# A change to a kernel

A Trainium2 kernel in Tile for eight cores. Each change is traced through the code before it is run; then its result is given, and at the end why.

## The inputs

From the reference program:

~~~python
D_MODEL = 1024
BATCH = 1
SEQ = 1024
DEPTH = 2
N_HEADS = 16
N_KV_HEADS = 4
HEAD_DIM = 64
GROUP = N_HEADS // N_KV_HEADS
ATTN_WIDTH = N_HEADS * HEAD_DIM
KV_WIDTH = N_KV_HEADS * HEAD_DIM
WINDOW = 128
BLOCK = 128
ATTN_IN = 2 * ATTN_WIDTH + 2 * KV_WIDTH
POOL_WIDTH = D_MODEL
POOL_WINDOWS = (2, 4, 8, 16)
N_POOL_GROUPS = len(POOL_WINDOWS)
POOL_GC = POOL_WIDTH // N_POOL_GROUPS
POOL_IN = 2 * POOL_WIDTH
N_MIXERS = 2
N_A = (DEPTH + 1) // 2
N_B = DEPTH // 2
EPS = 1e-6
DEPTH_2 = 1
GRID_W = 64
N_META = 16
NA_HEADS = 8
NA_HEAD_DIM = 64
NA_WIDTH = NA_HEADS * NA_HEAD_DIM
NA_WIN_H = 8
NA_WIN_W = 16
HG_HEADS = 4
HG_DK = 128
HG_DV = 128
HG_KDIM = HG_HEADS * HG_DK
HG_VDIM = HG_HEADS * HG_DV
HG_CHUNK = 16
D_FF = 4 * D_MODEL
IN_SPLIT = (NA_WIDTH, NA_WIDTH, NA_WIDTH,
            HG_KDIM, HG_KDIM, HG_KDIM, HG_VDIM, HG_VDIM,
            D_MODEL, D_MODEL)
IN_COLS = sum(IN_SPLIT)
_drawn_inputs = setup_float32
def setup_float32(seed=0):
    out = dict(first_inputs(seed))
    for name, value in second_inputs(seed + 1).items():
        if name != "x":
            out[name + "_2"] = value
    return out
def setup_float32(seed=0):
    import zlib
    import numpy as np
    out = dict(_drawn_inputs(seed))
    spreads = {}
    factors = {'attn_sinks': 8.0, 'hg_norm_2': 3.246, 'na_rpb_2': 8.0, 'hg_lb_logits_2': 3.477}
    for name, (base, spread) in spreads.items():
        noise = np.random.default_rng([zlib.crc32(name.encode()), seed]).standard_normal(out[name].shape)
        drawn = base * np.exp(spread * noise) if base else spread * noise
        out[name] = __import__('jax').numpy.asarray(drawn.astype(out[name].dtype))
    for name, factor in factors.items():
        out[name] = (out[name] * factor).astype(out[name].dtype)
    return out
def setup_inputs():
    return {k: jnp.asarray(v).astype(jnp.bfloat16) for k, v in setup_float32(0).items()}
~~~

## The kernel

This version passes the check below. Parts that the changes do not touch are left out, as marked.

~~~python
import ml_dtypes
import numpy as np
import concourse.bass as bass
import concourse.tile as tile
from concourse import mybir
from concourse.kernels.custom_comms.mesh import (
    tile_mesh_allgather_device,
    tile_mesh_alltoall_device,
)
from concourse.kernels.custom_comms.operand import get_peer_info
from concourse.libnrt import (
    TRN2_NUM_CORES_PER_NODE,
    PhysicalAddress,
    logical_to_physical_core_id,
)
BF = mybir.dt.bfloat16
F32 = mybir.dt.float32
U16 = mybir.dt.uint16
ACT = mybir.ActivationFunctionType
ALU = mybir.AluOpType
AX = mybir.AxisListType
G = [list(range(8))]
EPS = 1e-6
NEG = -1e30
NRING = 10
T2 = 17
T4 = 9
LEVELS = (1, 2, 4, 8, 16, 32, 64)
def input_shard_spec():
    return {}
# ... lines 31 to 44 left out
    halo = np.zeros((8, 128, 4, 16), np.float32)
# ... lines 46 to 80 left out
    par = np.zeros((8, 128, 2), np.float32)
# ... lines 82 to 85 left out
def kernel(tc, ins, outs):
    nc = tc.nc
    v, s, pe, gp, sy = nc.vector, nc.scalar, nc.tensor, nc.gpsimd, nc.sync
    C = {k: nc.inline_tensor(a, name="cst_" + k) for k, a in _consts().items()}
    pid = nc.partition_id()
    lo, hi = slice(0, 64), slice(64, 128)
    import contextlib
    with contextlib.ExitStack() as ctx:
        P = lambda name, bufs: ctx.enter_context(tc.sbuf_pool(name=name, bufs=bufs))
# ... lines 95 to 97 left out
        sp = P("small", 3)
        psum = ctx.enter_context(tc.psum_pool(name="psum", bufs=6))
        psumt = ctx.enter_context(tc.psum_pool(name="psumt", bufs=2))
        dpool = ctx.enter_context(tc.tile_pool(name="dram", bufs=1, space=bass.MemoryType.DRAM))
        ctx.enter_context(nc.allow_non_contiguous_dma(reason="per-core columns and small tables"))
        ctx.enter_context(tc.manual_schedule())
        def mm_bank():
            return psum.tile([128, 512], F32, name="mm", tag="mm")
        def tr_bank():
            return psumt.tile([128, 1024], BF, name="tr", tag="tr")
        def t2(name, shape=(128, 8, 128), dt=BF):
            return ap.tile(list(shape), dt, name=name, tag="t2", bufs=T2)
        def t4(name, shape=(128, 1024), dt=F32):
            return ap.tile(list(shape), dt, name=name, tag="t4", bufs=T4)
        def wtile():
            return wp.tile([128, 8, 512], BF, name="w", tag="w")
        def kpn(src, p=128):
            return src.rearrange("(k p) n -> p k n", p=p)
        def wload(src, c0, n=512):
            t = wtile()
            sy.dma_start(out=t[:, :, :n], in_=kpn(src[:, c0 : c0 + n]))
            return t
        X = ins["x"][0]
# ... lines 121 to 123 left out
        zeros = cp.tile([128, 128], BF, name="zeros")
        v.memset(zeros[:], 0.0)
        def keep_warm(n):
            b = mm_bank()
            for _ in range(n):
                pe.matmul(b[:].rearrange("p (a n) -> p a n", a=4), zeros[:], zeros[:, None, :].to_broadcast([128, 4, 128]), start=True, stop=True, skip_group_check=True)
        mhalf = cp.tile([128, 4], F32, name="mhalf")
        gp.memset(mhalf[:], -0.5)
        warm = cp.tile([128, 4], F32, name="warm")
        s.activation(warm[:], mhalf[:], ACT.Tanh)
        ident = cp.tile([128, 128], BF, name="ident")
        s.dma_start(out=ident[:], in_=C["ident"][:])
        rows = cp.tile([44, 128], BF, name="rows")
        s.dma_start(out=rows[0:16], in_=ins["norm_g"][:].rearrange("i (k p) -> (i k) p", p=128))
        zt = ap.tile([23, 64], BF, name="zt")
        gp.memset(zt[:], 0.0)
        s.dma_start(out=zt[4:19, 17:48], in_=ins["na_rpb_2"][0, bass.ds(pid, 1)].rearrange("o a b -> (o a) b"))
        swa = cp.tile([128, 512], BF, name="swa")
# ... lines 142 to 145 left out
        parity = cp.tile([128, 2], F32, name="parity")
        s.dma_start(out=parity[:], in_=C["par"][bass.ds(pid, 1)].rearrange("o p n -> (o p) n"))
        CT = dpool.tile([3, 16, 23, 32], BF, name="CT")
        def row_load(i, vec):
            n = 4 if i == 5 else 8
            sy.dma_start(out=rows[8 * i : 8 * i + n], in_=vec.rearrange("(k p) -> k p", p=128))
        W1 = ins["attn_w_in"][0]
        W2 = ins["pool_w_in"][0]
        WI = ins["w_in_2"][0]
        w_q = [wload(W1, 0)]
        w_kv = wload(W1, 1024)
        sink = cp.tile([128, 16], BF, name="sink")
        sy.dma_start(out=sink[:], in_=ins["attn_sinks"][0:1, :].partition_broadcast(128).rearrange("p o n -> p (o n)"))
        w_q.append(wload(W1, 512))
        row_load(2, ins["pool_scale"][0])
        row_load(3, ins["norm_mix_2"][0])
        w_z = [wload(W1, 1536), wload(W1, 2048)]
        row_load(4, ins["norm_mlp_2"][0])
        row_load(5, ins["hg_norm_2"][0])
        w_o1 = [wload(ins["attn_w_out"][0], 0), wload(ins["attn_w_out"][0], 512)]
        bands = cp.tile([128, 4, 128], BF, name="bands")
        sy.dma_start(out=bands[:], in_=C["bands"][bass.ds(pid, 1)].rearrange("o p g n -> (o p) g n"))
        halo = cp.tile([128, 4, 16], BF, name="halo")
        sy.dma_start(out=halo[:], in_=C["halo"][bass.ds(pid, 1)].rearrange("o p g n -> (o p) g n"))
        w_u = [wload(W2, 0), wload(W2, 512)]
        meta = t2("meta", (16, 1024))
        sy.dma_start(out=meta[:], in_=ins["meta_tokens_2"][:])
        lbl = ap.tile([128, 2], BF, name="lbl")
# ... lines 174 to 181 left out
        fg = cp.tile([128, 1024], BF, name="fg")
        sy.dma_start(out=fg[:], in_=ins["final_g"][:].partition_broadcast(128))
        w_o2 = [wload(ins["pool_w_out"][0], 0), wload(ins["pool_w_out"][0], 512)]
        nab = cp.tile([128, 6, 384], BF, name="nab")
        def bias_rows(hh):
            for rl in range(8):
                d0 = 4 + rl - 4 * hh
                gp.dma_start(
                    out=nab[rl * 16 : rl * 16 + 16, hh * 3 : hh * 3 + 3, :].rearrange("p c (a b) -> p c a b", a=12),
                    in_=CT[:, :, d0 : d0 + 12, :].rearrange("c p a b -> p c a b"),
                )
        gT = cp.tile([128, 44], F32, name="gT")
        gcol = {}
        def put_gcol(r0, r1, names):
            tb = tr_bank()
            pe.transpose(tb[:, 0:r1], rows[0:r1], ident[0:r1, 0:r1])
            v.tensor_copy(gT[:, r0:r1], tb[:, r0:r1])
            for i, name in enumerate(names):
                gcol[name] = gT[:, r0 + 8 * i : r0 + 8 * i + (4 if name == "hg" else 8)]
        def sq(parts, n=128, eng="s"):
            ss = sp.tile([128, 2], F32, name="ss", tag="ss", bufs=4)
            for i, a in enumerate(parts):
                junk = sp.tile([128, 1024], BF, name="junk", tag="junk", bufs=1)
                w = a.shape[-1]
                if eng == "s":
                    s.activation(junk[:n, 0:w], a, ACT.Square, scale=1.0 / 32, accum_out=ss[:n, i : i + 1])
                else:
                    v.scalar_tensor_tensor(junk[:n, 0:w], a, 1.0 / 1024, a, ALU.mult, ALU.mult, accum_out=ss[:n, i : i + 1])
            return ss
        def rstd(ss, n=128, parts=2):
            if parts == 1:
                v.tensor_scalar(ss[:n, 0:1], ss[:n, 0:1], EPS, None, ALU.add)
            else:
                v.tensor_scalar(ss[:n, 0:1], ss[:n, 0:1], ss[:n, 1:2], EPS, ALU.add, ALU.add)
            if parts == 3:
                v.tensor_tensor(ss[:n, 0:1], ss[:n, 0:1], ss[:n, 2:3], ALU.add)
            r = sp.tile([128, 1], F32, name="r", tag="r", bufs=4)
            gp.tensor_tensor(r[:n], ss[:n, 0:1], mhalf[:n, 0:1], ALU.pow)
            return r
        halves = [slice(0, 512), slice(512, 1024)]
        def to_T(src, r, gname, out3, n=128, split=True):
            h = scaled(src, r, n, split)
            transposed(h, gname, out3, n)
        def scaled(src, r, n=128, split=True):
            h = sp.tile([128, 1024], BF, name="h", tag="h", bufs=2)
            v.tensor_scalar(h[:n, halves[0]], src[:, halves[0]], r[:n], None, ALU.mult)
            if split:
                s.activation(h[:n, halves[1]], src[:, halves[1]], ACT.Copy, scale=r[:n])
            else:
                v.tensor_scalar(h[:n, halves[1]], src[:, halves[1]], r[:n], None, ALU.mult)
            return h
        def transposed(h, gname, out3, n=128):
            tbs = [tr_bank(), tr_bank()]
            for k in range(8):
                pe.transpose(tbs[k // 4][:, (k % 4) * n : (k % 4) * n + n], h[:n, k * 128 : (k + 1) * 128], ident[:n, :n])
            for i in range(2 if n < 128 else 1):
                v.tensor_tensor(
                    out3[:, 4 * i : 4 * i + 4], tbs[i][:, 0 : 4 * n].rearrange("p (k n) -> p k n", k=4),
                    gcol[gname][:, 4 * i : 4 * i + 4, None].to_broadcast([128, 4, n]), ALU.mult,
                )
            if n == 128:
                for k in range(4):
                    s.activation(out3[:, 4 + k], tbs[1][:, k * n : k * n + n], ACT.Copy, scale=gcol[gname][:, 4 + k : 5 + k])
        def silu2(dst, src, n=512):
            th = sp.tile([128, 512], F32, name="th", tag="th", bufs=2)
            s.activation(th[:, :n], src, ACT.Tanh, scale=0.5)
            v.scalar_tensor_tensor(dst, th[:, :n], 1.0, src, ALU.add, ALU.mult)
        hT = t4("hT", (128, 8, 256), BF)
        def square(src, dst):
            junk = sp.tile([128, 1024], BF, name="junk", tag="junk", bufs=1)
            s.activation(junk[:, 0 : src.shape[-1]], src, ACT.Square, scale=1.0 / 32, accum_out=dst)
        def sq2(x):
            ss = sp.tile([128, 2], F32, name="ss", tag="ss", bufs=4)
            square(x[:, halves[0]], ss[:, 0:1])
            junk2 = sp.tile([128, 512], F32, name="junk2", tag="th", bufs=2)
            v.scalar_tensor_tensor(junk2[:], x[:, halves[1]], 1.0 / 1024, x[:, halves[1]], ALU.mult, ALU.mult, accum_out=ss[:, 1:2])
            return ss
        ss_own = sq2(x_own)
# ... lines 260 to 262 left out
        for cv in range(3):
            zs = zt[:]
            s.dma_start(
                out=CT[cv].rearrange("c d b -> d c b"),
                in_=bass.AP(zs.tensor, zs.offset + 1 + 8 * cv, [list(zs.ap[0]), [1, 16], [1, 32]]),
            )
        keep_warm(22)
        put_gcol(0, 16, ["n0", "n1"])
        to_T(x_own[:], r_own, "n0", hT[:, :, 128:256], split=False)
        to_T(x_prev[:], r_prev, "n0", hT[:, :, 0:128], split=False)
        bias_rows(0)
        qT, szT, yT = t2("qT"), t2("szT"), t2("yT")
        flat = lambda t: t.rearrange("p j n -> p (j n)")
        def proj_T(w, hx):
            b = mm_bank()
            for j in range(4):
                for k in range(8):
                    pe.matmul(b[:, j * 128 : j * 128 + 128], w[:, k, j * 128 : j * 128 + 128], hx[:, k, :], start=k == 0, stop=k == 7)
            return b
        hO = hT[:, :, 128:256]
        def q_evac(c, b):
            s.activation(flat(qT[:, 4 * c : 4 * c + 4, :]), b[:], ACT.Copy, scale=0.125)
        nsink = cp.tile([128, 16], F32, name="nsink")
        v.tensor_scalar(nsink[:], sink[:], -1.0, None, ALU.mult)
        st = {}
        def att_m(u):
            c, two = divmod(u, 2)
            ll = slice(64 * two, 64 * two + 64)
            nm = sp.tile([128, 4], F32, name="nm", tag="nm")
            hs = nsink[:].rearrange("p (c j t) -> p c t j", c=2, t=2)[:, c, two]
            banks = []
            for jp in range(2):
                sb_ = mm_bank()
                pe.matmul(sb_[:], ident[:], swa[:], start=True, stop=False, skip_group_check=True)
                for ji in range(2):
                    j = 2 * jp + ji
                    pe.matmul(
                        sb_[:, ji * 256 : ji * 256 + 256], qT[ll, 4 * c + j, :], kTs[c][ll, j // 2, :],
                        start=False, stop=True, skip_group_check=True,
                    )
                v.tensor_reduce(nm[:, 2 * jp : 2 * jp + 2], sb_[:].rearrange("p (t n) -> p t n", t=2), AX.X, ALU.max, negate=True)
                banks.append(sb_)
            v.tensor_tensor(nm[:], nm[:], hs, ALU.min)
            es = sp.tile([128, 4], F32, name="es", tag="es")
            v.tensor_tensor(es[:], nm[:], hs, ALU.subtract)
            st[u] = banks, nm, es
        def att_e(u):
            banks, nm, es = st[u]
            pr = sp.tile([128, 4, 256], BF, name="pr", tag="pr", bufs=2)
            den = sp.tile([128, 4], F32, name="den", tag="den")
            for i in range(4):
                s.activation(pr[:, i], banks[i // 2][:, (i % 2) * 256 : (i % 2) * 256 + 256], ACT.Exp, bias=nm[:, i : i + 1], accum_out=den[:, i : i + 1])
            s.activation(es[:], es[:], ACT.Exp)
            st[u] = pr, den, es
        def att_n(u):
            pr, den, es = st[u]
            v.tensor_tensor(den[:], den[:], es[:], ALU.add)
            rd = sp.tile([128, 4], F32, name="rd", tag="rd")
            v.reciprocal(rd[:], den[:])
            for j in range(4):
                v.tensor_scalar(pr[:, j], pr[:, j], rd[:, j : j + 1], None, ALU.mult)
        def att_t(u):
            pr = st[u][0]
            tb = tr_bank()
            for j in range(4):
                for b in range(2):
                    pe.transpose(tb[:, (2 * j + b) * 128 : (2 * j + b) * 128 + 128], pr[:, j, b * 128 : b * 128 + 128], ident[:])
            pts = sp.tile([128, 1024], BF, name="pts", tag="pts", bufs=2)
            v.tensor_copy(pts[:], tb[:])
            st[u] = pts
        def att_o(u):
            c, two = divmod(u, 2)
            pts = st[u]
            if two == 0:
                st["ob"] = mm_bank()
            ob = st["ob"]
            for j in range(4):
                kv = (4 * c + j) // 2
                for b in range(2):
                    o = (2 * j + b) * 128
                    pe.matmul(
                        ob[64 * two : 64 * two + 64, j * 128 : j * 128 + 128], vt[:, b, kv * 64 : kv * 64 + 64], pts[:, o : o + 128],
                        start=b == 0, stop=b == 1, skip_group_check=True,
                    )
        def att_y(c):
            v.scalar_tensor_tensor(flat(yT[:, 4 * c : 4 * c + 4, :]), st["ob"][:], 0.5, flat(szT[:, 4 * c : 4 * c + 4, :]), ALU.mult, ALU.mult)
        qb = proj_T(w_q[0], hO)
        kTs = [ap.tile([128, 2, 256], BF, name=f"kT{i}", tag="t2", bufs=T2) for i in range(2)]
        for c in range(2):
            kb = mm_bank()
            for k in range(8):
                pe.matmul(kb[:, 0:256], w_kv[:, k, c * 128 : c * 128 + 128], hT[:, k, :], start=k == 0, stop=k == 7)
            cpy = (s.copy, v.tensor_copy)[c]
            for par, src in enumerate((lo, hi)):
                cpy(kTs[c][lo, par], kb[src, 0:256])
                cpy(kTs[c][hi, par], kb[src, 0:256])
        q_evac(0, qb)
        att_m(0)
        att_m(1)
        qb = proj_T(w_q[1], hO)
        att_e(0)
        att_n(0)
        v.tensor_scalar(flat(qT[:, 4:8, :]), qb[:], 0.125, None, ALU.mult)
        att_t(0)
        att_e(1)
        att_m(2)
        att_n(1)
        att_m(3)
        vt = t2("vt", (128, 2, 256))
        vb = mm_bank()
        for b in range(2):
            for k in range(8):
                pe.matmul(vb[:, b * 256 : b * 256 + 256], hT[:, k, b * 128 : b * 128 + 128], w_kv[:, k, 256:512], start=k == 0, stop=k == 7)
        v.tensor_copy(vt[:].rearrange("p c n -> p (c n)"), vb[:])
        att_o(0)
        att_e(2)
        att_t(1)
        zb0 = proj_T(w_z[0], hO)
        att_e(3)
        att_o(1)
        att_n(2)
        silu2(flat(szT[:, 0:4, :]), zb0[:])
        att_t(2)
        zb1 = proj_T(w_z[1], hO)
        att_y(0)
        att_n(3)
        att_o(2)
        silu2(flat(szT[:, 4:8, :]), zb1[:])
        put_gcol(16, 44, ["ps", "nx", "nm", "hg"])
        PC = [(0, slice(0, 512)), (1, slice(512, 768)), (1, slice(768, 1024))]
        def cols_mm(xT, w, ks, banks, i):
            n, cs = PC[i]
            o = slice(cs.start - 512 * n, cs.stop - 512 * n)
            for k in ks:
                pe.matmul(banks[i][:, o], xT[:, k, :], w[n][:, k, o], start=k == 0, stop=k == 7)
            return i, cs, banks[i][:, o]
        def first_half(xT, w):
            banks = [mm_bank() for _ in PC]
            for i in range(3):
                cols_mm(xT, w, range(4), banks, i)
            return banks
        def second_half(xT, w, banks):
            for i in range(3):
                yield cols_mm(xT, w, range(4, 8), banks, i)
        att_t(3)
        x1_banks = [mm_bank() for _ in PC]
        cols_mm(yT, w_o1, range(4), x1_banks, 0)
        att_o(3)
        att_y(1)
        for i in (1, 2):
            cols_mm(yT, w_o1, range(4), x1_banks, i)
        x1 = t4("x1")
        ss_x1 = sp.tile([128, 4], F32, name="ss_x1", tag="ss1")
        for i, cs, b in second_half(yT, w_o1, x1_banks):
            v.tensor_tensor(x1[:, cs], b, x_own[:, cs], ALU.add)
            square(x1[:, cs], ss_x1[:, i : i + 1])
        keep_warm(12)
        h1T = t2("h1T")
        to_T(x1[:], rstd(ss_x1, parts=3), "n1", h1T[:])
        h_meta = scaled(meta[:], rstd(sq([meta[:]], n=16), n=16, parts=1), 16, split=False)
        lb = ap.tile([128, 4], F32, name="lb")
        v.tensor_tensor(lb[:, 3:4], lbl[:, 1:2], lbl[:, 0:1], ALU.subtract)
        v.tensor_scalar(lb[:, 3:4], lb[:, 3:4], 80.0, None, ALU.min)
        s.activation(lb[:, 3:4], lb[:, 3:4], ACT.Exp)
        v.tensor_scalar(lb[:, 1:2], lb[:, 3:4], 1.0, None, ALU.add)
        v.reciprocal(lb[:, 0:1], lb[:, 1:2])
        v.tensor_scalar(lb[:, 1:2], lb[:, 0:1], lb[:, 3:4], 0.5, ALU.mult, ALU.mult)
        v.tensor_tensor(lb[:, 2:3], lb[:, 0:1], lb[:, 1:2], ALU.add)
        v.tensor_scalar(lb[:, 3:4], lb[:, 1:2], -1.0, None, ALU.mult)
        u = t2("u", (128, 1024))
        for n in range(2):
            b = mm_bank()
            for k in range(8):
                pe.matmul(b[:], h1T[:, k, :], w_u[n][:, k, :], start=k == 0, stop=k == 7)
            (s.copy, v.tensor_copy)[n](u[:, halves[n]], b[:])
        amT = ap.tile([128, 8, 16], BF, name="amT")
        uh = t2("uh", (128, 1024))
        with tc.collective(replica_groups=G, shared_outs=[uh[:]], sems=1) as cc:
            cc.remote_dma_broadcast_einops(uh[:], u[112:128, :], remote_sem=cc.sems[0], repeat="R p f -> S (R p) f")
            halo_trig = cc.last_trigger
            cc.wait_inc(cc.sems[0], 16, acquire=[uh[:]])
        def after(d, trigger):
            tc.add_manual_dep(
                d.ins, trigger.ins.name,
                mybir.DependencyInfo(mybir.DependencyClass.Sync, mybir.DependencyReason.DATA),
                reason="the gather goes first",
            )
        wtp = ap.tile([128, 8, 768], BF, name="wtp", tag="t12", bufs=1)
        for dst, src, n in (
            (128, 2048, 64), (192, 2560, 64),
            (256, 1536, 64), (320, 1024, 64),
            (0, 0, 64), (64, 512, 64),
        ):
            d = sy.dma_start(out=wtp[:, :, dst : dst + n], in_=kpn(WI[:, bass.ds(pid * 64 + src, n)]))
            after(d, halo_trig)
        sy.dma_start(out=wtp[:, :, 384:512], in_=kpn(WI[:, bass.ds((pid // 2) * 128 + 3072, 128)]))
# ... lines 459 to 464 left out
        jrev = cp.tile([128, 128], BF, name="jrev")
        sy.dma_start(out=jrev[:], in_=C["jrev"][:])
        lvl = cp.tile([128, 11, 32], U16, name="lvl")
        sy.dma_start(out=lvl[:], in_=C["lvl"][:])
        nfg = cp.tile([128, 1024], BF, name="nfg")
        sy.dma_start(out=nfg[:], in_=ins["norm_final_2"][:].partition_broadcast(128))
        bias_rows(1)
        szs = t2("szs")
        pT = t2("pT")
        for c in range(2):
            spz = t2("spz", (128, 4, 128))
            zb = proj_T(w_pz[c], h1T)
            if c == 0:
                pb, hb = [mm_bank(), mm_bank()], mm_bank()
                pb4 = [t[:].rearrange("p (c n) -> p c n", c=4) for t in pb]
                hb8 = hb[:, 0:128].rearrange("p (c n) -> p c n", c=8)
                for ct in range(8):
                    pe.matmul(pb4[ct // 4][:, ct % 4, :], u[:, ct * 128 : ct * 128 + 128], bands[:, ct // 2, :], start=True, stop=True)
                s.copy(pT[:, 0:4, 16:], pb4[0][:, :, 16:])
                v.tensor_copy(pT[:, 4:8, 16:], pb4[1][:, :, 16:])
                hh16 = sp.tile([128, 8, 16], F32, name="hh16", tag="hh16", bufs=1)
                v.tensor_copy(hh16[:, 0:4], pb4[0][:, :, 0:16])
                v.tensor_copy(hh16[:, 4:8], pb4[1][:, :, 0:16])
                transposed(h_meta, "nx", amT[:], 16)
            silu2(flat(spz[:]), zb[:])
            gp_ps = gcol["ps"][:, 4 * c : 4 * c + 4, None].to_broadcast([128, 4, 128])
            v.tensor_tensor(szs[:, 4 * c : 4 * c + 4], spz[:], gp_ps, ALU.mult)
        for ct in range(8):
            pe.matmul(hb8[:, ct], uh[:, ct * 128 : ct * 128 + 128], halo[:, ct // 2, :], start=True, stop=True)
        v.tensor_tensor(pT[:, :, 0:16], hb8, hh16[:], ALU.add)
        y2T = t2("y2T")
        for c in range(2):
            b = mm_bank()
            for j in range(4):
                g, m = (4 * c + j) // 2, (4 * c + j) % 2
                for k in range(2):
                    pe.matmul(b[:, j * 128 : j * 128 + 128], w_mix[:, 2 * g + k, m * 128 : m * 128 + 128], pT[:, 2 * g + k, :], start=k == 0, stop=k == 1)
            v.scalar_tensor_tensor(flat(y2T[:, 4 * c : 4 * c + 4, :]), b[:], 0.5, flat(szs[:, 4 * c : 4 * c + 4, :]), ALU.mult, ALU.mult)
        x2_banks = [mm_bank() for _ in PC]
        x2, y2 = t4("x2"), t4("y2")
        ss1 = sp.tile([128, 4], F32, name="ss1", tag="ss1")
        ss2 = sp.tile([128, 4], F32, name="ss2", tag="ss2")
        for i in range(3):
            _, cs, b = cols_mm(y2T, w_o2, range(8), x2_banks, i)
            v.tensor_tensor(x2[:, cs], b, x1[:, cs], ALU.add)
            v.tensor_tensor(y2[:, cs], x2[:, cs], fg[:, cs], ALU.mult)
            square(x2[:, cs], ss1[:, i : i + 1])
            square(y2[:, cs], ss2[:, i : i + 1])
        keep_warm(13)
        v.tensor_scalar(ss1[:, 0:1], ss1[:, 0:1], ss1[:, 1:2], EPS, ALU.add, ALU.add)
        v.tensor_tensor(ss2[:, 0:1], ss2[:, 0:1], ss2[:, 1:2], ALU.add)
        v.tensor_tensor(ss1[:, 0:1], ss1[:, 0:1], ss1[:, 2:3], ALU.add)
        v.tensor_scalar(ss2[:, 0:1], ss1[:, 0:1], EPS, ss2[:, 0:1], ALU.mult, ALU.add)
        v.tensor_tensor(ss2[:, 0:1], ss2[:, 0:1], ss2[:, 2:3], ALU.add)
        ra = sp.tile([128, 1], F32, name="ra", tag="ra")
        gp.tensor_tensor(ra[:], ss2[:, 0:1], mhalf[:, 0:1], ALU.pow)
        rx = sp.tile([128, 1], F32, name="rx", tag="rx")
        gp.tensor_tensor(rx[:], ss1[:, 0:1], mhalf[:, 0:1], ALU.pow)
        aT = t2("aT")
        to_T(y2[:], ra, "nx", aT[:])
        aTp = [t4(f"aT{i}", (128, 8, 2, 128), BF) for i in range(4)]
        with tc.collective(replica_groups=G, shared_outs=[a[:] for a in aTp], sems=4) as cc:
# ... lines 527 to 531 left out
        x3 = t4("x3")
        v.tensor_scalar(x3[:], y2[:], rx[:], None, ALU.mult)
        sgT = t2("sgT", (128, 4, 128))
        silu2(flat(sgT[:]), proj_T(w_g, aT)[:])
        sgh = t2("sgh", (128, 4, 128))
        v.scalar_tensor_tensor(sgh[:], sgT[:], 0.5, gcol["hg"][:, :, None].to_broadcast([128, 4, 128]), ALU.mult, ALU.mult)
        NT = 1040
        u_ = t4("u_", (128, NT))
        nak = t2("nak", (64, NT))
        ivm = ap.tile([16, 128], BF, name="ivm")
        nvm2 = ap.tile([128, 128], BF, name="nvm2")
        gp.memset(nvm2[:], 0.0)
        prs = [ap.tile([128, 512], BF, name=f"prn{i}") for i in range(4)]
        for i in range(4):
            gp.memset(prs[i][:, 400:512], 0.0)
        b = mm_bank()
        for t in range(2):
            for k in range(8):
                pe.matmul(b[:, t * 16 : t * 16 + 16], wtp[:, k, t * 128 : t * 128 + 128], amT[:, k, :], start=k == 0, stop=k == 7)
        v.tensor_copy(nak[:, 0:16], b[hi, 0:16])
        s.activation(u_[:, 0:16], b[:, 16:32], ACT.Tanh, scale=0.5)
        b = mm_bank()
        for k in range(8):
            pe.matmul(b[0:16, 0:192], amT[:, k, :], wtp[:, k, 320:512], start=k == 0, stop=k == 7)
        for t in range(2):
            v.tensor_scalar(nvm2[0:16, 64 * t : 64 * t + 64], b[0:16, 0:64], parity[0:16, t : t + 1], None, ALU.mult)
        v.tensor_copy(ivm[:], b[0:16, 64:192])
        v.tensor_tensor(nab[:], nab[:], namv, ALU.add)
        first = []
        def wload2(out, src):
            h = out.shape[1] // 2
            d = sy.dma_start(out=out[:, 0:h], in_=src[:, 0:h])
            sy.dma_start(out=out[:, h:], in_=src[:, h:])
            if not first:
                after(d, trig)
                first.append(d)
        def full(src, c0):
            t = wtile()
            wload2(t[:], kpn(src[:, c0 : c0 + 512]))
            return t
        rows4 = lambda t: t[:].rearrange("p a b -> p (a b)").rearrange("p (k n) -> p k n", k=4)
# ... lines 573 to 585 left out
        def tp(m0, half):
            b = mm_bank()
            for k in range(8):
                pe.matmul(b[:], wtp[:, k, m0 : m0 + 128], aTp[k // 2][:, 4 * half : 4 * half + 4, k % 2, :], start=k == 0, stop=k == 7)
            return b
# ... lines 591 to 594 left out
        lb_, c_, lbc, nc_ = (lb[:, i : i + 1] for i in range(4))
        gp.memset(Sx[hi, 0:16], 0.0)
        gp.memset(Px[lo, 0:16], 0.0)
        bq = [mm_bank(), mm_bank()]
        for kp in range(4):
            for half in range(2):
# ... lines 601 to 603 left out
        for half in range(2):
            th = sp.tile([128, 512], F32, name="th", tag="th", bufs=2)
            s.activation(th[lo], bq[half][lo, :], ACT.Tanh, scale=0.5)
            ths.append(th)
        tots = {1: F}
        def tot_of(h):
            n0 = 0 if h <= 8 else 16
            tot = tots[h]
            tv = tot[:, n0 // h :].rearrange("p (b two) -> p b two", two=2) if h > 1 else tot[:].rearrange("p (b two) -> p b two", two=2)
            return tv
        def next_tot(h):
            tv = tot_of(h)
            nb = tv.shape[1]
            nt = ap.tile([128, nb], F32, name=f"tot{h}")
            v.tensor_tensor(nt[:, :, None], tv[:, :, 0:1], tv[:, :, 1:2], ALU.mult)
            tots[2 * h] = nt
        def nv_windows(half):
            b3 = bq[half][hi, :].rearrange("p (a r c) -> p a r c", r=4, c=64)
            for g in range(4):
                s.copy(nvw[half][hi, :, g], b3[:, :, :, W0[g] : W0[g] + 32])
        for half in range(2):
            cs = halves[half]
# ... lines 626 to 645 left out
        def kk_copy():
            gp.tensor_scalar(kk[:], u_[:, 16:], lb[:, 3:4], lb[:, 1:2], ALU.mult, ALU.add)
        def qk(half):
            lev["qk", half] = tp(0, half)
        def qk_out(half):
            cs = halves[half]
            b = lev["qk", half]
            s.activation(
                naq[:, cs].rearrange("p (g r c) -> p r g c", g=4, r=8),
                b[lo, :].rearrange("p (r g c) -> p r g c", g=4, r=8), ACT.Copy, scale=0.125,
            )
            s.copy(nak[:, 16 + 512 * half : 528 + 512 * half], b[hi, :])
        def ivs(half, js=range(4)):
            if 0 in js:
                lev["iv", half] = mm_bank()
            b = lev["iv", half]
            for j in js:
                for k in range(8):
                    pe.matmul(b[:, j * 128 : j * 128 + 128], aTp[k // 2][:, 4 * half + j, k % 2, :], wtp[:, k, 384:512], start=k == 0, stop=k == 7)
        def iv_out(half):
            s.copy(flat(iv[:, 4 * half : 4 * half + 4, :]), lev["iv", half][:])
        At, KsT, Qin = t2("At"), t2("KsT"), t2("Qin")
        Ac = ap.tile([128, 8, 32], BF, name="Ac", tag="t1", bufs=1)
        kmT = ap.tile([64, 16], BF, name="kmT")
        lev = {}
        def level(h, fwd=None, bwd=None):
# ... lines 672 to 674 left out
            T = t2(f"T{h}", (128, NT))
# ... lines 676 to 702 left out
        def q_in_pool():
            fl = lambda t: t[:, 16:].rearrange("p (b two h) -> p b two h", two=2, h=64)
            e1 = tot_of(64)[:, :, 1:2].to_broadcast([128, 8, 64])
            Qo = Qin[:].rearrange("p c (two h) -> p c two h", two=2)
            gp.tensor_tensor(Qo[hi, :, 0], fl(Sx)[hi, :, 0], e1[hi], ALU.mult)
        def q_in():
            fl = lambda t: t[:, 16:].rearrange("p (b two h) -> p b two h", two=2, h=64)
            Qo = Qin[:].rearrange("p c (two h) -> p c two h", two=2)
            s.copy(Qo[hi, :, 1], fl(Sx)[hi, :, 1])
            s.copy(Qo[lo, :, 0], fl(Px)[lo, :, 0])
# ... lines 713 to 742 left out
        def diag_mm():
            b = mm_bank()
            for c in range(8):
                for blk in range(4):
                    r0 = 32 * blk
                    pe.matmul(b[r0 : r0 + 32, c * 32 : c * 32 + 32], k3[:, c, r0 : r0 + 32], q3[:, c, r0 : r0 + 32], start=True, stop=True)
            lev["d"] = b
        def diag_out():
            v.copy_predicated(Ac[:], lvl[:, 10:11, :].to_broadcast([128, 8, 32]), lev["d"][:, 0:256].rearrange("p (c n) -> p c n", c=8))
        def merge():
            for blk in range(4):
                r = slice(32 * blk, 32 * blk + 32)
                (v.tensor_copy, s.copy)[blk % 2](At[r, :, 32 * blk : 32 * blk + 32], Ac[r])
# ... lines 756 to 761 left out
        def na_v():
            lev["vw"] = tr_bank()
            for rb in range(4):
                for g in range(4):
                    o = (rb * 4 + g) * 64
                    pe.transpose(lev["vw"][:, o : o + 64], nvw[rb // 2][hi, rb % 2, g].rearrange("p r c -> p (r c)"), ident[hi, 64:128])
        def vw_out():
            s.copy(vwt[:], lev["vw"][:])
        def vw_place():
            v4 = vwt[:].rearrange("p (a b c) -> p a b c", a=4, b=4)
            for i in range(2):
                for t in range(2):
                    gp.tensor_scalar(vw[i][:, :, :, 64 * t : 64 * t + 64], v4[:, 2 * i : 2 * i + 2], parity[:, t : t + 1], None, ALU.mult)
        def na_s(i):
            hh, g = divmod(i, 4)
            cv = (0, 1, 1, 2)[g]
            b = mm_bank()
            lq = naq[:, i * 128 : i * 128 + 128]
            pe.matmul(b[:, 0:384], jrev[:], nab[:, hh * 3 + 2 - cv, :], start=True, stop=False, skip_group_check=True)
            pe.matmul(b[:, 0:384], lq, k3n[:, 4 * hh : 4 * hh + 12, W0[g] : W0[g] + 32], start=False, stop=True, skip_group_check=True)
            pe.matmul(b[:, 384:400], lq, nak[:, 0:16], start=True, stop=True, skip_group_check=True)
            na[i] = b
        def na_m(i):
            nm = sp.tile([128, 1], F32, name="nm1", tag="nm1")
            v.tensor_reduce(nm[:], na[i][:, 0:400], AX.X, ALU.max, negate=True)
            na[i] = na[i], nm
        def na_e(i):
            b, nm = na[i]
            pr = prs[i % 4]
            den = sp.tile([128, 1], F32, name="den1", tag="den1")
            s.activation(pr[:, 0:400], b[:, 0:400], ACT.Exp, bias=nm[:], accum_out=den[:])
            na[i] = pr, den
        def na_n(i, eng=None):
            pr, den = na[i]
            rd = sp.tile([128, 1], F32, name="rd1", tag="rd1")
            v.reciprocal(rd[:], den[:])
            (eng or v).tensor_scalar(pr[:, 0:400], pr[:, 0:400], rd[:], None, ALU.mult)
        def na_t(i):
            pr = na[i][0]
            tb = tr_bank()
            for j in range(4):
                pe.transpose(tb[:, j * 128 : j * 128 + 128], pr[:, j * 128 : j * 128 + 128], ident[:])
            na[i] = tb
        def na_c(i, cpy=None):
            tb = na[i]
            pt = sp.tile([128, 512], BF, name="ptn", tag="ptn", bufs=2)
            (cpy or s.copy)(pt[:], tb[:, 0:512])
            na[i] = pt, tb
        def na_o(i):
            hh, g = divmod(i, 4)
            pt, tb = na[i]
            ob = tb[:, 512:768].bitcast(F32)
            for j in range(3):
                pe.matmul(ob, vw[(hh + j) // 2][:, (hh + j) % 2, g, :], pt[:, j * 128 : j * 128 + 128], start=j == 0, stop=False, skip_group_check=True)
            pe.matmul(ob, nvm2[:], pt[:, 384:512], start=False, stop=True, skip_group_check=True)
            na[i] = ob
        def na_w(i, cpy=None):
            hh, g = divmod(i, 4)
            ob = na[i]
            (cpy or v.tensor_copy)(
                ona4[:, 8 * hh : 8 * hh + 8, 16 * g : 16 * g + 16], ob.rearrange("p (r c) -> p r c", r=8)
            )
        tgl = [t2(f"tgl{i}") for i in range(2)]
        def gate(gi, half):
            for p in range(2):
                gate_part(gi, half, p)
        def gate_part(gi, half, p):
            if p == 0:
                lev["g", gi, half] = mm_bank()
            b, m0 = lev["g", gi, half], 512 + 128 * gi
            for k in range(4 * p, 4 * p + 4):
                pe.matmul(b[:], wtp[:, k, m0 : m0 + 128], aTp[k // 2][:, 4 * half : 4 * half + 4, k % 2, :], start=k == 0, stop=k == 7)
        def gate_out(gi, half):
            b = lev["g", gi, half]
            s.activation(tgl[gi][:, 4 * half : 4 * half + 4, :], b[:].rearrange("p (r t) -> p r t", r=4), ACT.Tanh, scale=0.5)
        Kst, Sb, oh = t2("Kst"), t2("Sb"), t2("oh")
        Dc = ap.tile([128, 8], F32, name="Dc")
        km = ap.tile([16, 64], BF, name="km")
        St = t4("St", (128, 8, 128))
        def state_dc():
            tot = tots[128] = ap.tile([128, 8], F32, name="tot128")
            t64 = tot_of(64)
            gp.tensor_tensor(tot[:, :, None], t64[:, :, 0:1], t64[:, :, 1:2], ALU.mult)
            gp.tensor_copy(Dc[lo], tot[lo])
            for j in range(8):
                gp.tensor_copy(Dc[hi, j : j + 1], tot[hi, 7 - j : 8 - j])
            gp.memset(St[hi, 0, :], 0.0)
            gp.memset(Sb[hi, 7, :], 0.0)
        def km_t():
            lev["km"] = tr_bank()
            pe.transpose(lev["km"][0:16, 0:64], kmT[:], ident[lo, 0:64])
        def km_out():
            s.copy(km[:], lev["km"][0:16, 0:64])
        def s0_mm():
            lev["s0"] = lev["km"][:, 512:768].bitcast(F32)
            pe.matmul(lev["s0"][lo], km[:], ivm[:], start=True, stop=True)
        def s0_out():
            s.copy(St[lo, 0, :], lev["s0"][lo])
        def state_t():
            tbs = [tr_bank(), tr_bank()]
            for i, c in enumerate((0, 7, 1, 6, 2, 5, 3, 4)):
                pe.transpose(tbs[i // 4][:, (i % 4) * 128 : (i % 4) * 128 + 128], KsT[:, c, :], ident[:])
            v.tensor_copy(flat(Kst[:, 0:4]), tbs[0][:, 0:512])
            s.copy(flat(Kst[:, 4:8]), tbs[1][:, 0:512])
        def state_u():
            U = [mm_bank(), mm_bank()]
            slot = {0: 0, 7: 1, 1: 2, 6: 3, 2: 4, 5: 5, 3: 6, 4: 7}
            for j in range(7):
                for half, c in ((lo, j), (hi, 7 - j)):
                    pe.matmul(U[j // 4][half, (j % 4) * 128 : (j % 4) * 128 + 128], Kst[:, slot[c], half], iv[:, c, :], start=True, stop=True)
            lev["U"] = U
        def scan(j):
            v.scalar_tensor_tensor(St[:, j + 1, :], St[:, j, :], Dc[:, j : j + 1], lev["U"][j // 4][:, (j % 4) * 128 : (j % 4) * 128 + 128], ALU.mult, ALU.add)
            s.copy(Sb[hi, 6 - j], St[hi, j + 1])
            if j in (2, 4, 6):
                a = {2: 0, 4: 4, 6: 6}[j]
                v.tensor_copy(Sb[lo, a : j + 2], St[lo, a : j + 2])
        def state_out():
            bA, bB = mm_bank(), mm_bank()
            for i, c in enumerate((3, 4, 2, 5, 1, 6, 0, 7)):
                b = (bA, bB)[i // 4]
                o = slice((c - 2) * 128, (c - 1) * 128) if i < 4 else slice((c % 4) * 128 if c < 2 else (c - 4) * 128, ((c % 4) + 1) * 128 if c < 2 else (c - 3) * 128)
                pe.matmul(b[:, o], At[:, c, :], iv[:, c, :], start=True, stop=False)
                pe.matmul(b[:, o], Qin[:, c, :], Sb[:, c, :], start=False, stop=True)
            s.activation(flat(oh[:, 2:6, :]), bA[:], ACT.Copy, scale=0.5)
            v.tensor_scalar(flat(oh[:, 0:2, :]), bB[:, 0:256], 0.5, None, ALU.mult)
            v.tensor_scalar(flat(oh[:, 6:8, :]), bB[:, 256:512], 0.5, None, ALU.mult)
# ... lines 889 to 896 left out
        ssq = sp.tile([128, 4], F32, name="ssq", tag="ssq")
        rq = sp.tile([128, 4], F32, name="rq", tag="rq")
# ... lines 899 to 901 left out
        def hg_sum():
            gp.tensor_tensor(o4[:], ohr4[:, :, 0], ohr4[:, :, 1], ALU.add)
        def hg_sq():
            for i in range(4):
                junk = sp.tile([128, 1024], BF, name="junk", tag="junk", bufs=1)
                if i < 2:
                    s.activation(junk[:, 0:128], o4[:, i], ACT.Square, scale=128**-0.5, accum_out=ssq[:, i : i + 1])
                else:
                    v.scalar_tensor_tensor(og[:, i * 128 : i * 128 + 128], o4[:, i], 1.0 / 128, o4[:, i], ALU.mult, ALU.mult, accum_out=ssq[:, i : i + 1])
        def hg_rstd():
            v.tensor_scalar(ssq[:], ssq[:], EPS, None, ALU.add)
            gp.tensor_tensor(rq[:], ssq[:], mhalf[:], ALU.pow)
            for i in range(4):
                gp.tensor_scalar(og[:, i * 128 : i * 128 + 128], o4[:, i], rq[:, i : i + 1], None, ALU.mult)
        def hg_t():
            tb = lev["og"] = tr_bank()
            for i in range(4):
                pe.transpose(tb[:, i * 128 : i * 128 + 128], og[:, i * 128 : i * 128 + 128], ident[:])
        def hg_norm():
            tb = lev["og"]
            v.tensor_tensor(flat(ogT[:]), tb[:, 0:512], flat(sgh[:]), ALU.mult)
        def hg_proj(n):
            bh = mm_bank()
            for j in range(4):
                o = slice(j * 128, j * 128 + 128)
                for k in range(4):
                    pe.matmul(bh[:, o], w_hgv[:, k, 512 * n + j * 128 : 512 * n + j * 128 + 128], ogT[:, k, :], start=k == 0, stop=k == 3)
            v.scalar_tensor_tensor(tbs[:, 4 * n : 4 * n + 4], tg[1][:, 4 * n : 4 * n + 4, :], 1.0, bh[:].rearrange("p (j t) -> p j t", j=4), ALU.add, ALU.mult)
# ... lines 930 to 1036 left out
        for n in range(2):
# ... lines 1038 to 1042 left out
            tas = sp.tile([128, 4, 128], F32, name="tas", tag="th", bufs=2)
# ... lines 1044 to 1047 left out
        ss4 = sp.tile([128, 4], F32, name="ss4", tag="ss1")
        for i, cs, b in second_half(mixT, w_ow, x4_banks):
# ... lines 1050 to 1057 left out
        hid = ap.tile([128, 32, 128], BF, name="hid", tag="t12", bufs=1)
        for n in range(8):
            b = proj_T(w_up[n], mT)
            rl = sp.tile([128, 512], F32, name="rl", tag="th", bufs=2)
# ... lines 1062 to 1064 left out
        ss5 = sp.tile([128, 4], F32, name="ss5", tag="ss1")
        x5_banks = [mm_bank() for _ in PC]
        def down(i, ks):
            n, cs = PC[i]
            o = slice(cs.start - 512 * n, cs.stop - 512 * n)
            for k in ks:
                pe.matmul(x5_banks[i][:, o], hid[:, k, :], rows4(w_dn[k // 4])[:, k % 4, cs], start=k == 0, stop=k == 31)
            return cs, x5_banks[i][:, o]
# ... lines 1073 to 1106 left out
~~~

## The check

Each version is built for the chip and then run in the instruction-level simulator with its race detector on. The run must end, and the outputs must be finite and agree with the reference within bounds. A version can fail by a data race, a semaphore race, a deadlock, NaN or inf, wrong values, a read of memory that it has not written, or a refusal by the build. The simulator fills memory that was never written with NaN and refuses most reads of bytes that still belong to an earlier tile. Tile gives a tile its slot at its first write; tiles of one tag take their slots in the order in which the code first writes them, while other ready work may be reordered; a deadlock over slots is found when the kernel is built.

## Change 1, to the kernel above

~~~diff
--- before.py
+++ after.py
@@ -266,10 +266,12 @@
                 out=CT[cv].rearrange("c d b -> d c b"),
                 in_=bass.AP(zs.tensor, zs.offset + 1 + 8 * cv, [list(zs.ap[0]), [1, 16], [1, 32]]),
             )
-        keep_warm(22)
+        keep_warm(24)
         put_gcol(0, 16, ["n0", "n1"])
         to_T(x_own[:], r_own, "n0", hT[:, :, 128:256], split=False)
+        keep_warm(3)
         to_T(x_prev[:], r_prev, "n0", hT[:, :, 0:128], split=False)
+        keep_warm(3)
         bias_rows(0)
         qT, szT, yT = t2("qT"), t2("szT"), t2("yT")
         flat = lambda t: t.rearrange("p j n -> p (j n)")
@@ -327,15 +329,17 @@
             for j in range(4):
                 for b in range(2):
                     pe.transpose(tb[:, (2 * j + b) * 128 : (2 * j + b) * 128 + 128], pr[:, j, b * 128 : b * 128 + 128], ident[:])
+            st[u] = tb
+        def att_c(u, cpy):
             pts = sp.tile([128, 1024], BF, name="pts", tag="pts", bufs=2)
-            v.tensor_copy(pts[:], tb[:])
+            cpy(pts[:], st[u][:])
             st[u] = pts
         def att_o(u):
             c, two = divmod(u, 2)
             pts = st[u]
             if two == 0:
-                st["ob"] = mm_bank()
-            ob = st["ob"]
+                st["ob", c] = mm_bank()
+            ob = st["ob", c]
             for j in range(4):
                 kv = (4 * c + j) // 2
                 for b in range(2):
@@ -345,49 +349,56 @@
                         start=b == 0, stop=b == 1, skip_group_check=True,
                     )
         def att_y(c):
-            v.scalar_tensor_tensor(flat(yT[:, 4 * c : 4 * c + 4, :]), st["ob"][:], 0.5, flat(szT[:, 4 * c : 4 * c + 4, :]), ALU.mult, ALU.mult)
+            v.scalar_tensor_tensor(flat(yT[:, 4 * c : 4 * c + 4, :]), st["ob", c][:], 0.5, flat(szT[:, 4 * c : 4 * c + 4, :]), ALU.mult, ALU.mult)
         qb = proj_T(w_q[0], hO)
+        q_evac(0, qb)
         kTs = [ap.tile([128, 2, 256], BF, name=f"kT{i}", tag="t2", bufs=T2) for i in range(2)]
         for c in range(2):
             kb = mm_bank()
             for k in range(8):
                 pe.matmul(kb[:, 0:256], w_kv[:, k, c * 128 : c * 128 + 128], hT[:, k, :], start=k == 0, stop=k == 7)
-            cpy = (s.copy, v.tensor_copy)[c]
-            for par, src in enumerate((lo, hi)):
-                cpy(kTs[c][lo, par], kb[src, 0:256])
-                cpy(kTs[c][hi, par], kb[src, 0:256])
-        q_evac(0, qb)
+            for dst in (lo, hi):
+                for par, src in enumerate((lo, hi)):
+                    s.copy(kTs[c][dst, par], kb[src, 0:256])
+        vt = t2("vt", (128, 2, 256))
+        def vb_mm(b):
+            if b == 0:
+                st["vb"] = mm_bank()
+            for k in range(8):
+                pe.matmul(st["vb"][:, b * 256 : b * 256 + 256], hT[:, k, b * 128 : b * 128 + 128], w_kv[:, k, 256:512], start=k == 0, stop=k == 7)
         att_m(0)
         att_m(1)
         qb = proj_T(w_q[1], hO)
         att_e(0)
+        v.tensor_scalar(flat(qT[:, 4:8, :]), qb[:], 0.125, None, ALU.mult)
+        vb_mm(0)
         att_n(0)
-        v.tensor_scalar(flat(qT[:, 4:8, :]), qb[:], 0.125, None, ALU.mult)
+        att_m(2)
+        att_e(1)
         att_t(0)
-        att_e(1)
-        att_m(2)
+        vb_mm(1)
         att_n(1)
         att_m(3)
-        vt = t2("vt", (128, 2, 256))
-        vb = mm_bank()
-        for b in range(2):
-            for k in range(8):
-                pe.matmul(vb[:, b * 256 : b * 256 + 256], hT[:, k, b * 128 : b * 128 + 128], w_kv[:, k, 256:512], start=k == 0, stop=k == 7)
-        v.tensor_copy(vt[:].rearrange("p c n -> p (c n)"), vb[:])
+        att_e(2)
+        att_c(0, s.copy)
+        s.copy(vt[:].rearrange("p c n -> p (c n)"), st["vb"][:])
+        att_t(1)
+        att_e(3)
+        att_c(1, v.tensor_copy)
         att_o(0)
-        att_e(2)
-        att_t(1)
+        att_n(2)
+        att_o(1)
         zb0 = proj_T(w_z[0], hO)
-        att_e(3)
-        att_o(1)
-        att_n(2)
+        att_t(2)
+        att_c(2, v.tensor_copy)
+        zb1 = proj_T(w_z[1], hO)
+        att_n(3)
         silu2(flat(szT[:, 0:4, :]), zb0[:])
-        att_t(2)
-        zb1 = proj_T(w_z[1], hO)
+        att_o(2)
+        att_t(3)
+        att_c(3, s.copy)
+        silu2(flat(szT[:, 4:8, :]), zb1[:])
         att_y(0)
-        att_n(3)
-        att_o(2)
-        silu2(flat(szT[:, 4:8, :]), zb1[:])
         put_gcol(16, 44, ["ps", "nx", "nm", "hg"])
         PC = [(0, slice(0, 512)), (1, slice(512, 768)), (1, slice(768, 1024))]
         def cols_mm(xT, w, ks, banks, i):
@@ -404,7 +415,6 @@
         def second_half(xT, w, banks):
             for i in range(3):
                 yield cols_mm(xT, w, range(4, 8), banks, i)
-        att_t(3)
         x1_banks = [mm_bank() for _ in PC]
         cols_mm(yT, w_o1, range(4), x1_banks, 0)
         att_o(3)
@@ -474,6 +484,11 @@
         for c in range(2):
             spz = t2("spz", (128, 4, 128))
             zb = proj_T(w_pz[c], h1T)
+            if c == 1:
+                for ct in range(8):
+                    pe.matmul(hb8[:, ct], uh[:, ct * 128 : ct * 128 + 128], halo[:, ct // 2, :], start=True, stop=True)
+                v.tensor_tensor(pT[:, :, 0:16], hb8, hh16[:], ALU.add)
+            silu2(flat(spz[:]), zb[:])
             if c == 0:
                 pb, hb = [mm_bank(), mm_bank()], mm_bank()
                 pb4 = [t[:].rearrange("p (c n) -> p c n", c=4) for t in pb]
@@ -485,13 +500,8 @@
                 hh16 = sp.tile([128, 8, 16], F32, name="hh16", tag="hh16", bufs=1)
                 v.tensor_copy(hh16[:, 0:4], pb4[0][:, :, 0:16])
                 v.tensor_copy(hh16[:, 4:8], pb4[1][:, :, 0:16])
-                transposed(h_meta, "nx", amT[:], 16)
-            silu2(flat(spz[:]), zb[:])
             gp_ps = gcol["ps"][:, 4 * c : 4 * c + 4, None].to_broadcast([128, 4, 128])
             v.tensor_tensor(szs[:, 4 * c : 4 * c + 4], spz[:], gp_ps, ALU.mult)
-        for ct in range(8):
-            pe.matmul(hb8[:, ct], uh[:, ct * 128 : ct * 128 + 128], halo[:, ct // 2, :], start=True, stop=True)
-        v.tensor_tensor(pT[:, :, 0:16], hb8, hh16[:], ALU.add)
         y2T = t2("y2T")
         for c in range(2):
             b = mm_bank()
@@ -501,15 +511,22 @@
                     pe.matmul(b[:, j * 128 : j * 128 + 128], w_mix[:, 2 * g + k, m * 128 : m * 128 + 128], pT[:, 2 * g + k, :], start=k == 0, stop=k == 1)
             v.scalar_tensor_tensor(flat(y2T[:, 4 * c : 4 * c + 4, :]), b[:], 0.5, flat(szs[:, 4 * c : 4 * c + 4, :]), ALU.mult, ALU.mult)
         x2_banks = [mm_bank() for _ in PC]
+        for i in range(3):
+            cols_mm(y2T, w_o2, range(4), x2_banks, i)
+        transposed(h_meta, "nx", amT[:], 16)
         x2, y2 = t4("x2"), t4("y2")
         ss1 = sp.tile([128, 4], F32, name="ss1", tag="ss1")
         ss2 = sp.tile([128, 4], F32, name="ss2", tag="ss2")
         for i in range(3):
-            _, cs, b = cols_mm(y2T, w_o2, range(8), x2_banks, i)
+            _, cs, b = cols_mm(y2T, w_o2, range(4, 8), x2_banks, i)
             v.tensor_tensor(x2[:, cs], b, x1[:, cs], ALU.add)
             v.tensor_tensor(y2[:, cs], x2[:, cs], fg[:, cs], ALU.mult)
             square(x2[:, cs], ss1[:, i : i + 1])
-            square(y2[:, cs], ss2[:, i : i + 1])
+            if i < 2:
+                square(y2[:, cs], ss2[:, i : i + 1])
+            else:
+                junk2 = sp.tile([128, 512], F32, name="junk2", tag="th", bufs=2)
+                v.scalar_tensor_tensor(junk2[:, 0:256], y2[:, cs], 1.0 / 1024, y2[:, cs], ALU.mult, ALU.mult, accum_out=ss2[:, i : i + 1])
         keep_warm(13)
         v.tensor_scalar(ss1[:, 0:1], ss1[:, 0:1], ss1[:, 1:2], EPS, ALU.add, ALU.add)
         v.tensor_tensor(ss2[:, 0:1], ss2[:, 0:1], ss2[:, 1:2], ALU.add)
~~~

### Trace

**1. The hunks in order.**
- Warm-up: `keep_warm(22)` becomes 24, and two `keep_warm(3)` calls are added. Each takes one more `mm` bank.
- `att_t` splits into `att_t` (PE transposes, `st[u] = tb`) and `att_c(u, cpy)` (copy to `pts`).
- The output bank is keyed `st["ob", c]`.
- The attention sequence is reordered. `q_evac(0, qb)` moves up, all kT copies go to ACT, and `vb` is filled in two parts by `vb_mm`.
- Pool part: the halo matmuls and the `pT[:, :, 0:16]` add move into `c == 1`, `silu2` moves ahead of the band block, and `transposed(h_meta, ...)` moves after the first x2 matmuls.
- The x2 accumulation splits into k 0–3 and 4–7. The last `y2` square goes to VectorE with a `th`-tagged scratch.

**2. Does each head unit keep its `st[u]` order?** The chain must run m, e, n, t, c, o, because each stage reinterprets `st[u]`.
- u=0: `att_m(0)`, `att_e(0)`, `att_n(0)`, `att_t(0)`, `att_c(0, s.copy)`, `att_o(0)`.
- u=1: m, e(1), n(1) before `att_m(3)`, then `att_t(1)`, `att_c(1, v.tensor_copy)`, `att_o(1)`.
- u=2: m(2), e(2), n(2) after `att_o(0)`, then t(2), c(2), o(2).
- u=3: m(3), e(3), n(3), t(3), c(3), then `att_o(3)` after the first x1 piece.

`att_n` leaves the tuple in place and `att_t` takes `st[u][0]`, which is `pr`. All four chains have the right types.

**3. Are operands written before they are read?** `att_m(2)` uses `4 * c + j` with c=1, so it reads `qT[:, 4:8]`; the `v.tensor_scalar` that writes it now stands right after `att_e(0)`, ahead of `att_m(2)`. `kTs[1]` is complete before `att_m(0)`: the loops over `dst` and `(par, src)` give lo/0/lo, lo/1/hi, hi/0/lo and hi/1/hi, the same four writes as before. `vt` is copied after both `vb_mm` calls and before `att_o(0)`. `att_y(0)` follows `att_o(0)`, `att_o(1)` and the `szT[:, 0:4]` silu; `att_y(1)` follows o(2), o(3) and the second silu.

**4. Can the six `mm` slots lock?** First writes in order: three warm banks (1–3), Q0 (4), kb0 and kb1 (5, 6), S0a and S0b (7, 8), S1a and S1b (9, 10), Q1 (11), vb (12), S2a and S2b (13, 14), S3a and S3b (15, 16), ob0 (17), zb0 (18), zb1 (19), ob1 (20), x1 (21–23).

Counting six back gives these waits:
- S2a needs S0a, freed by `att_e(0)`.
- S3a needs S1a, freed by `att_e(1)`, written before `att_m(3)`.
- ob0 needs Q1, freed by the `qT[:, 4:8]` evacuation.
- zb0 needs vb, freed by the `vt` copy.
- zb1 and ob1 need S2a and S2b, freed by `att_e(2)`.
- x1's first two need S3a and S3b, freed by `att_e(3)`.
- x1's third needs ob0, freed by `att_y(0)`.

Each release precedes its taker in the code, so these waits form no cycle. The following warm bank and the two `u` banks take the slots of zb0, zb1 and ob1, and `att_y(1)` frees ob1 first.

**5. Do the two `tr` slots hold?** T0 is drained by `att_c(0)` before `att_t(1)`. T2 needs T0's slot, and T3 needs T1's, freed by `att_c(1)`. `put_gcol(16, 44)` needs T2's, freed by `att_c(2)`. At most two are live.

**6. Small rotating tags.** `pr` has two buffers. pr2 in `att_e(2)` needs `att_t(0)`, which is four calls earlier. pr3 in `att_e(3)` needs `att_t(1)`, the call immediately before it. `pts` has two: pts2 needs `att_o(0)`, pts3 needs `att_o(1)`, and both come earlier. `nm`, `es` and `den` have three: the fourth `nm` needs `att_e(0)`, while the fourth `es` and `den` need `att_n(0)`. None waits forward.

**7. Can strict queue order create a cycle?** ACT runs e(2), c(0), the `vt` copy, then e(3). c(0) waits on PE's t(0), the copy on `vb_mm(1)`, and e(3) on m(3) and t(1). PE's m(3) waits only on e(1), and t(1) on n(1). No PE instruction ahead of these waits on a later ACT one. Weight loads blocked on the ring see `w_kv` freed sooner, since `vb_mm(1)` now precedes `att_m(3)`.

**8. Accumulation bits.** In the vb bank, half b=0 finishes at k=7 before b=1 starts at `start=k == 0`. The Trainium skill's PSUM page says such a start clears bits, not data, over the bank, so the first half's values survive. The two `ob` groups run j by j, each closed by b=1 before the next. In x2 each PC index has its own bank. k=0 alone starts, k 4–7 adds, and the interposed transposes go to `tr` banks, so the bits remain set.

**9. Halo move.** At c=0 the band block defines `hb8` and fills `hh16`; at c=1 the eight halo matmuls write `hb`, after `zb`'s projection. `hh16` has one buffer, written once and read once. `uh` is still acquired by `cc.wait_inc(cc.sems[0], 16, acquire=[uh[:]])`, and its send precedes this read, so no core withholds data while waiting. First writes of `mm` become zb0, pb0, pb1, zb1, hb: five, all drained before the x2 banks need them. `pT` columns 0–15 and 16–127 are both written before the mix matmuls.

**10. Is `h_meta` overwritten before its later transpose?** Tag `h` has two buffers. After `h_meta` the next `h` is in `to_T(y2[:], ...)`, later than `transposed(h_meta, ...)`, and takes x1's slot. `amT` is first read in the `wtp` matmuls after the gather block, so it is written in time. The collective's inner lines are left out; the printed `amT` use is later.

**11. Operand legality and values.** `s.copy` reads bf16 or fp32 PSUM into SBUF; the PSUM page allows ScalarE reads of any dtype. The hb8 add has one PSUM input. `junk2[:, 0:256]` matches `y2[:, cs]`, 256 wide for i=2; 1/1024 equals the squared scale 1/32; `accum_out` is fp32 and fills `ss2[:, 2:3]`, read later. Its `th` slot belongs to a finished silu. The scratch reuses an existing tag, so no space grows.

**12. The `t2` tag.** First-write order permutes: qT goes ahead of kT, and spz ahead of pT. Released tiles end no later than before in a way that binds: `uh`, `hT` and kT are read at or before their old places, except `kTs[1]`, whose last read in `att_m(3)` now stands behind both `vb_mm` calls. Some `t2` tiles may be in omitted lines, but no printed release moves after a taker.

**13. Weighing.** No fault emerged. The riskiest new access is `att_e(3)`'s write to pr1's slot, closed by `att_t(1)` placed just before it; next is the deferred read of `h_meta`, closed by the two `h` buffers. The remaining doubt lies in slots hidden by omitted lines. The forecast is a pass.

Verdict before the run: it passes the check (chance of passing: 90 in 100).

### Result

The version passed the check.

## Why change 1 passed

A near version read memory that it had not written, or went out of bounds:

~~~text
concourse.bass_interp.WorkerFailure: Worker process crashed during simulation: 1 (exit code 1), 2 (exit code 1), 3 (exit code 1), 4 (exit code 1), 5 (exit code 1), 6 (exit code 1), 7 (exit code 1), 8 (exit code 1)
Worker 1 raised RuntimeError: Attempt to read data for psum tensor mm_643 (id: 28) accessed memory that's potentially conflicting with
- mm_429 (line 105, id: 17)
(The other workers' errors are in this exception's `raised`, and on stderr.)
~~~

From that version to this one:

~~~diff
--- before.py
+++ after.py
@@ -339,6 +339,6 @@
             pts = st[u]
             if two == 0:
-                st["ob"] = mm_bank()
-            ob = st["ob"]
+                st["ob", c] = mm_bank()
+            ob = st["ob", c]
             for j in range(4):
                 kv = (4 * c + j) // 2
@@ -350,5 +350,5 @@
                     )
         def att_y(c):
-            v.scalar_tensor_tensor(flat(yT[:, 4 * c : 4 * c + 4, :]), st["ob"][:], 0.5, flat(szT[:, 4 * c : 4 * c + 4, :]), ALU.mult, ALU.mult)
+            v.scalar_tensor_tensor(flat(yT[:, 4 * c : 4 * c + 4, :]), st["ob", c][:], 0.5, flat(szT[:, 4 * c : 4 * c + 4, :]), ALU.mult, ALU.mult)
         qb = proj_T(w_q[0], hO)
         q_evac(0, qb)
~~~

The move that could most easily have broken this version puts `att_o(2)` ahead of `att_y(0)`. In the kernel before the change, `att_y(0)` stands before `att_o(2)`, so a single `st["ob"]` entry was enough. Now `att_o(2)` has `two == 0` and takes a fresh `mm_bank()` while the first output bank still awaits its reader. The lines `st["ob", c] = mm_bank()`, `ob = st["ob", c]` and the `st["ob", c][:]` in `att_y` keep the two apart: units 0 and 1 fill the c=0 bank and `att_y(0)` reads that one.

The near version has the same order with one key. There `att_o(2)` rebinds `st["ob"]`, so `att_y(0)` reads the c=1 bank across all 128 partitions. Only partitions 0–63 are written by then, because `att_o(3)`, which fills 64–127, comes later. The rest still belongs to an earlier `mm` tile, and the simulator refuses the read: `mm_643` "potentially conflicting with" `mm_429`. The message gives ids 28 and 17. Counting the PSUM tiles in the order in which the printed code takes them, `tr` tiles included, the 28th is the c=1 output bank and the 17th is the `vb` bank, so `mm_643` is the former and `mm_429` the latter. The deciding rule, that the simulator refuses most reads of bytes that still belong to an earlier tile, comes from the check's text and the message; the rebinding comes from the code.

On a chip. No chip run of this version is shown, and a pass in the simulator leaves that open.

The trace in hindsight. The forecast was right, but the reason for the new key was not found. Step 1 lists "keyed `st["ob", c]`". Step 3 checks that `att_y(0)` follows its two writers, yet not that `att_o(2)`, which also precedes it, would have replaced a single entry. Step 13 is false in "The riskiest new access is `att_e(3)`'s write to pr1's slot": the near version fails at the output bank. Step 12, under the `t2` tag, is false in listing "`uh`, `hT` and kT": `hT` comes from `t4`. The order of first writes in step 4 recounts correctly, with ob1 the twentieth `mm` bank. Its pairing by "Counting six back", which gives ob1 the slot of S2b, is not what the near version's message shows: there ob1 lies on bytes of the `vb` bank. The release that this needs, the `vt` copy, also stands before `att_o(2)`, so the step's conclusion holds. The pass settles the doubt of steps 10, 12 and 13 about tiles in left-out lines, for the slots when the kernel is built and for the rest in the simulator only.

To carry over. When a reordering lets a later group's first step run before an earlier group's reader, check every dictionary entry the two share: a single key that the later step rebinds hands the reader a tile that is only partly written.
